# A change to a kernel

A Trainium2 kernel in Tile for eight cores. Each change is traced through the code before it is run; then its result is given, and at the end why.

## The inputs

From the reference program:

~~~python
D_MODEL = 1024
BATCH = 1
SEQ = 1024
DEPTH = 1
D_A = 2 * D_MODEL
CHUNK = 128
G_A = D_A // 128
N_HEADS_B = 8
HEAD_DIM_B = 128
D_B = N_HEADS_B * HEAD_DIM_B
PATTERNS = ((128, 1), (512, 4), (2048, 16))
N_SIDE = 64
BLK = 64
NEG = -1e30
EPS = 1e-6
SPLIT_WIDTHS = (D_A, D_A, D_A, D_B, D_B, D_B, D_B, D_MODEL, D_MODEL)
N_IN = sum(SPLIT_WIDTHS)
SPLIT_OFFS = tuple(int(o) for o in np.cumsum(SPLIT_WIDTHS)[:-1])
kernel_name = "hybrid_gmlp_dilated_attn_encoder"
_first_inputs = setup_float32
_narrow_inputs = setup_float32
_drawn_inputs = setup_float32
def setup_float32(seed: int = 0) -> dict:
    key = jax.random.key(0)
    ks = jax.random.split(key, 14)
    f32 = jnp.float32
    nrm = lambda k, shape, scale: jax.random.normal(k, shape, f32) * scale
    return {
        "x": jax.random.normal(ks[0], (BATCH, SEQ, D_MODEL), f32),
        "w_in": nrm(ks[1], (DEPTH, D_MODEL, N_IN), D_MODEL ** -0.5),
        "b_gate": nrm(ks[2], (DEPTH, 2 * D_MODEL), 0.02),
        "g_pre": 1.0 + nrm(ks[3], (DEPTH, D_MODEL), 0.02),
        "g_post": 1.0 + nrm(ks[4], (DEPTH, D_MODEL), 0.02),
        "sgu_ln_g": 1.0 + nrm(ks[5], (DEPTH, D_A), 0.02),
        "sgu_ln_b": nrm(ks[6], (DEPTH, D_A), 0.02),
        "w_spatial": nrm(ks[7], (DEPTH, G_A, CHUNK, CHUNK), CHUNK ** -0.5),
        "b_spatial": 1.0 + nrm(ks[8], (DEPTH, G_A, CHUNK), 0.1),
        "w_proj_a": nrm(ks[9], (DEPTH, D_A, D_MODEL), D_A ** -0.5),
        "w_proj_b": nrm(ks[10], (DEPTH, D_B, D_MODEL), D_B ** -0.5),
        "w_out": nrm(ks[11], (DEPTH, D_MODEL, D_MODEL), D_MODEL ** -0.5),
    }
def setup_float32(seed=0):
    import zlib
    import numpy as np
    out = dict(_first_inputs(seed))
    spreads = {}
    factors = {}
    for name, (base, spread) in spreads.items():
        noise = np.random.default_rng([zlib.crc32(name.encode()), seed]).standard_normal(out[name].shape)
        drawn = base * np.exp(spread * noise) if base else spread * noise
        out[name] = __import__('jax').numpy.asarray(drawn.astype(out[name].dtype))
    for name, factor in factors.items():
        out[name] = (out[name] * factor).astype(out[name].dtype)
    return out
def setup_float32(seed=0):
    out = dict(_narrow_inputs(seed))
    wider = {'b_gate': 11.25, 'g_post': 4.57, 'sgu_ln_g': 6.56, 'sgu_ln_b': 6.38}
    for name, times in wider.items():
        mean = out[name].mean()
        out[name] = (mean + times * (out[name] - mean)).astype(out[name].dtype)
    return out
def setup_float32(seed=0):
    import zlib
    import numpy as np
    out = dict(_drawn_inputs(seed))
    spreads = {}
    factors = {}
    for name, (base, spread) in spreads.items():
        noise = np.random.default_rng([zlib.crc32(name.encode()), seed]).standard_normal(out[name].shape)
        drawn = base * np.exp(spread * noise) if base else spread * noise
        out[name] = __import__('jax').numpy.asarray(drawn.astype(out[name].dtype))
    for name, factor in factors.items():
        out[name] = (out[name] * factor).astype(out[name].dtype)
    return out
def setup_inputs():
    return {k: jnp.asarray(v).astype(jnp.bfloat16) for k, v in setup_float32(0).items()}
~~~

## The kernel

This version passes the check below.

~~~python
import math
import numpy as np
import concourse.bass as bass
from concourse import mybir
from concourse.kernels.custom_comms.operand import DstId, remote_transfer
from concourse.libnrt import (
    PhysicalAddress,
    get_dma_mask_from_physical,
    logical_to_physical_core_id,
)
from concourse.kernels.custom_comms.mesh import (
    tile_mesh_allgather_device,
    tile_mesh_alltoall_device,
)
BF = mybir.dt.bfloat16
F32 = mybir.dt.float32
AF = mybir.ActivationFunctionType
OP = mybir.AluOpType
GROUPS = [list(range(8))]
D, S, NH = 1024, 1024, 8
DA = 2048
EPS = 1e-6
TW = 1920
ET = mybir.EngineType
def input_shard_spec():
    a8 = ("core_a", "core_b", "hbm")
    return {
        "sgu_ln_g": (None, a8),
        "sgu_ln_b": (None, a8),
        "w_spatial": (None, a8, None, None),
        "b_spatial": (None, a8, None),
    }
def bias_tables():
    z = np.arange(-1023, 1024)
    d = np.abs(z)
    cnt = (
        (d <= 64).astype(np.float64)
        + ((d % 4 == 0) & (d <= 256))
        + ((d % 16 == 0) & (d <= 1024))
    )
    out = np.empty((NH, 128, TW), np.float32)
    idx = np.arange(TW)[None, :] - 896 - np.arange(128)[:, None] + 1023
    for h in range(NH):
        slope = 2.0 ** (-8.0 * (h + 1) / NH)
        with np.errstate(divide="ignore"):
            f = np.where(cnt > 0, -slope * d + np.log(np.maximum(cnt, 1)), -1e30)
        out[h] = f.astype(np.float32)[np.clip(idx, 0, 2046)]
    return out
def rank0_route(arm):
    rank = arm.logical % 8
    dst = logical_to_physical_core_id(arm.logical - rank, arm.node_id_4, trn_type="TRN2")
    pa = PhysicalAddress.from_phys(dst)
    return rank, pa.rid, pa.pnc, get_dma_mask_from_physical(arm.pa.phys, dst)
def kernel(tc, ins, outs):
    nc = tc.nc
    V, A, P, T, SP = nc.vector, nc.scalar, nc.gpsimd, nc.tensor, nc.sync
    x = ins["x"][0]
    w_in = ins["w_in"][0]
    out = outs[0][0]
    tabs = nc.inline_tensor(bias_tables(), name="attn_bias")
    ident = nc.inline_tensor(np.eye(128, dtype=np.float32), name="ident")
    pid = nc.partition_id()
    with (
        tc.sbuf_pool(name="c", bufs=1) as c,
        tc.sbuf_pool(name="w2", bufs=2) as w2,
        tc.sbuf_pool(name="w3", bufs=3) as w3,
        tc.psum_pool(name="mm", bufs=4) as pm,
        tc.psum_pool(name="ps", bufs=2) as pss,
        tc.manual_schedule(engines={ET.PE, ET.Activation, ET.DVE}),
    ):
        A.preload_act_table_set("natural_log_exp_and_others")
        idf = c.tile([128, 128], F32, name="idf")
        A.dma_start(idf[:], ident[:, :])
        xall = c.tile([128, 8, 1024], BF, name="xall", tag="xall")
        xs = [xall[:, b, :] for b in range(8)]
        wi = w_in.rearrange("(p k) n -> p k n", p=128)
        def wload(name, off, width, **kw):
            t = c.tile([128, 4, 2, width], BF, name=name, **kw)
            SP.dma_start(t[:].rearrange("p j e n -> p (j e) n"), wi[:, :, bass.ds(pid * width + off, width)])
            return t
        def xload(b):
            SP.dma_start(xs[b], x[128 * b:128 * (b + 1), :])
        xload(0)
        g_pre = c.tile([128, 1024], BF, name="g_pre", tag="gpost")
        SP.dma_start(g_pre[:], ins["g_pre"][0:1, :].broadcast_to([128, 1024]))
        xload(1)
        w_va = wload("w_va", DA, 256)
        for b in range(2, 8):
            xload(b)
        w_u = wload("w_u", 0, 256)
        w_qk = c.tile([128, 2, 4, 2, 128], BF, name="w_qk")
        w_vz = c.tile([128, 2, 4, 2, 128], BF, name="w_vz")
        w_q, w_k, w_vb, w_zb = w_qk[:, 0], w_qk[:, 1], w_vz[:, 0], w_vz[:, 1]
        def hload(t, o):
            SP.dma_start(t.rearrange("p j e n -> p (j e) n"), wi[:, :, bass.ds(pid * 128 + 3 * DA + 1024 * o, 128)])
        hload(w_k, 1)
        hload(w_q, 0)
        hload(w_vb, 2)
        bias = c.tile([128, TW], F32, name="bias")
        SP.dma_start(bias[:], tabs[bass.ds(pid, 1), :, :].rearrange("o p x -> (o p) x"))
        w_z = wload("w_z", 2 * DA, 256)
        hload(w_zb, 3)
        ws = c.tile([128, 2, 128], BF, name="ws")
        SP.dma_start(ws[:], ins["w_spatial"][0].rearrange("g p q -> p g q"))
        bs = c.tile([1, 2, 128], BF, name="bs")
        SP.dma_start(bs[:], ins["b_spatial"][0:1, :, :])
        lng = c.tile([128, 256], BF, name="lng")
        SP.dma_start(lng[:], ins["sgu_ln_g"][0:1, :].broadcast_to([128, 256]))
        lnb = c.tile([128, 256], BF, name="lnb")
        SP.dma_start(lnb[:], ins["sgu_ln_b"][0:1, :].broadcast_to([128, 256]))
        bg = c.tile([128, 16], BF, name="bg")
        SP.dma_start(bg[:], ins["b_gate"][0].rearrange("(m p) -> p m", p=128), allow_slow_non_contiguous=True)
        w_gs, wpa, wpbs, wos = [], [], [], []
        def late(lst, name, tag, shape, src):
            t = c.tile(shape, BF, name=name, tag=tag)
            A.dma_start(t[:], src)
            lst.append(t)
        def ld_g(i):
            o = 3 * DA + 4 * 1024 + 512 * i
            late(w_gs, f"w_g{i}", f"w_g{i}", [128, 8, 512], wi[:, :, o:o + 512])
        def ld_pa(i):
            late(wpa, f"wpa{i}", f"wpa{i}", [128, 4, 1024], ins["w_proj_a"][0].rearrange("(k p) n -> p k n", p=128)[:, 4 * i:4 * i + 4, :])
        def ld_pb(i):
            late(wpbs, f"wpb{i}", ["w_va", "w_u", "w_qk", "w_z"][i], [128, 2, 1024],
                 ins["w_proj_b"][0].rearrange("(k p) n -> p k n", p=128)[:, 2 * i:2 * i + 2, :])
        def ld_o(i):
            late(wos, f"wo{i}", f"w_g{i}", [128, 4, 1024], ins["w_out"][0].rearrange("(k p) n -> p k n", p=128)[:, 4 * i:4 * i + 4, :])
        xown = c.tile([128, 1024], BF, name="xown")
        SP.dma_start(xown[:], x[bass.ds(pid * 128, 128), :])
        zero = c.tile([128, 512], BF, name="zero")
        V.memset(zero[:], 0.0)
        epsc = c.tile([128, 1], F32, name="epsc")
        V.memset(epsc[:], EPS)
        lhalf = c.tile([128, 1], F32, name="lhalf")
        V.memset(lhalf[:], math.log(0.5))
        ones = c.tile([1, 128], BF, name="ones")
        V.memset(ones[:], 1.0)
        bgh = c.tile([128, 16], F32, name="bgh")
        P.tensor_scalar(bgh[:], bg[:], 0.5, None, OP.mult)
        idb = c.tile([128, 128], BF, name="idb")
        P.tensor_copy(idb[:], idf[:])
        pw = pm.tile([128, 512], F32, name="mm")
        for i in range(11):
            T.matmul(pw[:], zero[:, 0:128], zero[:], start=True, stop=True)
        xT = c.tile([128, 4, 1024, 2], BF, name="xT")
        xTf = xT[:].rearrange("p j t e -> p j (t e)").bitcast(F32)
        vg = c.tile([128, 8, 256], BF, name="vg")
        vb = c.tile([128, 8, 128], BF, name="vb")
        st = c.tile([128, 8, 2], F32, name="st")
        junk = c.tile([128, 1024], BF, name="junk", tag="ya")
        junk2 = c.tile([128, 1024], BF, name="junk2", tag="yaT")
        ss = c.tile([128, 8], F32, name="ss")
        rr = c.tile([128, 8], F32, name="rr")
        def sumsq(b, eng):
            if eng is V:
                V.tensor_tensor_reduce(junk2[:], xs[b], xs[b], 1.0, 0.0, OP.mult, OP.add, ss[:, b:b + 1])
            else:
                A.activation(junk[:], xs[b], AF.Square, accum_out=ss[:, b:b + 1])
        def rms(lo, hi):
            A.activation(rr[:, lo:hi], ss[:, lo:hi], AF.Ln, bias=epsc[:], scale=1.0 / D)
            A.activation(rr[:, lo:hi], rr[:, lo:hi], AF.Exp, scale=-0.5)
        xn, pt = {}, {}
        def gmul(b, eng):
            xn[b] = w3.tile([128, 1024], BF, name=f"xn{b % 2}")
            eng.tensor_tensor(xn[b][:], xs[b], g_pre[:], OP.mult)
        def trans(b):
            V.tensor_scalar(xn[b][:], xn[b][:], rr[:, b:b + 1], None, OP.mult)
            pt[b] = pss.tile([128, 4, 128], F32, name="big")
            for j in range(4):
                T.transpose(pt[b][:, j, :], xn[b][:].bitcast(F32).rearrange("t (p j) -> t j p", j=4)[:, j, :], idf[:])
        def evac(b, eng):
            o = xTf[:, :, 128 * b:128 * (b + 1)]
            if eng is V:
                V.tensor_copy(o, pt[b][:])
            else:
                A.copy(o, pt[b][:])
        pvs = {}
        def v_a(b):
            if b % 2 == 0:
                pvs[b // 2] = pm.tile([128, 2, 256], F32, name="mm")
            pv = pvs[b // 2][:, b % 2, :]
            for j in range(4):
                for e in range(2):
                    T.matmul(pv, xT[:, j, 128 * b:128 * (b + 1), e], w_va[:, j, e, :],
                             start=(b % 2 == 0 and j + e == 0), stop=(j + e == 4), skip_group_check=True)
        def v_out(i):
            A.activation(vg[:, 2 * i:2 * i + 2, :], pvs[i][:], AF.Gelu_apprx_tanh)
        def v_stat(b):
            s6 = w2.tile([128, 6], F32, name="s6")
            V.bn_stats(s6[:], vg[:, b, :])
            V.bn_aggr(st[:, b, :], s6[:])
        sumsq(0, A)
        rms(0, 1)
        gmul(0, V)
        trans(0)
        evac(0, V)
        sumsq(1, A)
        rms(1, 2)
        gmul(1, V)
        gmul(3, P)
        v_a(0)
        trans(1)
        evac(1, V)
        sumsq(2, A)
        rms(2, 3)
        gmul(2, V)
        gmul(5, P)
        v_a(1)
        trans(2)
        evac(2, V)
        sumsq(3, A)
        sumsq(4, V)
        rms(3, 5)
        trans(3)
        v_a(2)
        evac(3, V)
        gmul(4, V)
        gmul(7, P)
        sumsq(5, A)
        rms(5, 6)
        trans(4)
        v_a(3)
        evac(4, V)
        trans(5)
        v_a(4)
        evac(5, V)
        gmul(6, V)
        sumsq(6, A)
        sumsq(7, A)
        rms(6, 8)
        trans(6)
        v_a(5)
        evac(6, V)
        trans(7)
        v_a(6)
        evac(7, V)
        v_a(7)
        for i in range(4):
            v_out(i)
            v_stat(2 * i)
            v_stat(2 * i + 1)
        m2 = c.tile([128, 8], F32, name="m2")
        V.tensor_tensor(m2[:], st[:, :, 0], st[:, :, 0], OP.mult)
        V.tensor_tensor(st[:, :, 1], st[:, :, 1], m2[:], OP.add)
        sta = c.tile([128, 8, 16], F32, name="sta")
        tile_mesh_allgather_device(
            tc, sta[:], st[:].rearrange("p b s -> p (b s)"), "R p f -> S p R f", replica_groups=GROUPS
        )
        xTo = c.tile([128, 4, 128, 2], BF, name="xTo")
        V.tensor_copy(
            xTo[:].rearrange("p j t e -> p j (t e)"),
            xT[:].rearrange("p j t e -> p j (t e)")[:, :, bass.ds(pid * 256, 256)],
        )
        def proj(w, m, h):
            p = pm.tile([128, 512], F32, name="mm")
            for j in range(4):
                for e in range(2):
                    T.matmul(
                        p[:], w[:, j, e, 128 * m:128 * (m + 1)], xT[:, j, 512 * h:512 * (h + 1), e],
                        start=(j + e == 0), stop=(j == 3 and e == 1),
                    )
            return p
        uz = c.tile([128, 2, 1024], BF, name="uz")
        zb = c.tile([128, 1024], BF, name="zb")
        for m in range(2):
            for h in range(2):
                p = proj(w_u, m, h)
                A.activation(uz[:, m, 512 * h:512 * (h + 1)], p[:], AF.Gelu_apprx_tanh)
                ld_g(2 * m + h)
        sum2 = c.tile([128, 16], F32, name="sum2")
        V.tensor_reduce(sum2[:], sta[:].rearrange("p r f -> p f r"), axis=mybir.AxisListType.X, op=OP.add)
        V.tensor_scalar(sum2[:], sum2[:], 0.125, None, OP.mult)
        mv = sum2[:].rearrange("p (b s) -> p b s", s=2)
        var = c.tile([128, 8], F32, name="var")
        V.tensor_tensor(var[:], mv[:, :, 0], mv[:, :, 0], OP.mult)
        V.tensor_tensor(var[:], mv[:, :, 1], var[:], OP.subtract)
        V.tensor_scalar(var[:], var[:], 0.0, EPS, OP.max, OP.add)
        A.preload_act_table_set("natural_log_exp_and_others")
        rstd = c.tile([128, 8], F32, name="rstd")
        A.activation(rstd[:], var[:], AF.Ln)
        A.activation(rstd[:], rstd[:], AF.Exp, scale=-0.5)
        for b in range(8):
            V.tensor_scalar(vg[:, b, :], vg[:, b, :], mv[:, b, 0:1], rstd[:, b:b + 1], OP.subtract, OP.mult)
        V.tensor_tensor(vg[:], vg[:], lng[:].unsqueeze(1).broadcast_to([128, 8, 256]), OP.mult)
        V.tensor_tensor(vg[:], vg[:], lnb[:].unsqueeze(1).broadcast_to([128, 8, 256]), OP.add)
        wsT = c.tile([128, 2, 128], BF, name="wsT")
        for g in range(2):
            p = pm.tile([128, 128], BF, name="mm")
            T.transpose(p[:], ws[:, g, :], idb[:])
            V.tensor_copy(wsT[:, g, :], p[:])
        qT = c.tile([128, 1024], BF, name="qT")
        kT = c.tile([128, 1024], BF, name="kT")
        for h in range(2):
            p = proj(w_k, 0, h)
            A.copy(kT[:, 512 * h:512 * (h + 1)], p[:])
            ld_pa(h)
        for h in range(2):
            p = proj(w_q, 0, h)
            A.mul(qT[:, 512 * h:512 * (h + 1)], p[:], 128 ** -0.5)
            ld_pa(2 + h)
        A.preload_act_table_set("exp_and_others")
        PT = c.tile([128, 4, 1024, 2], BF, name="PT", tag="xall")
        pns = {}
        mns, prs, ls, sbs, pss_ = {}, {}, {}, {}, {}
        def scores(b):
            ps = pss_[b] = pss.tile([128, 1024], F32, name="big")
            for h in range(2):
                T.matmul(ps[:, 512 * h:512 * (h + 1)], qT[:, 128 * b:128 * (b + 1)], kT[:, 512 * h:512 * (h + 1)])
        def smax(b):
            ps = pss_[b]
            sb = w2.tile([128, 1024], F32, name="sb")
            mx = w2.tile([128, 1], F32, name="mx")
            o = 896 - 128 * b
            V.tensor_tensor_reduce(sb[:], ps[:], bias[:, o:o + 1024], -1.0, 3e38, OP.add, OP.min, mx[:])
            pr = prs[b] = w2.tile([128, 4, 128, 2], BF, name="pr")
            ls[b] = w2.tile([128, 1], F32, name="l")
            A.activation(
                pr[:].rearrange("p j k e -> p j e k"),
                sb[:].rearrange("p (j e k) -> p j e k", j=4, e=2),
                AF.Exp, bias=mx[:], scale=-1.0, accum_out=ls[b][:],
            )
        def snorm(b):
            rl = w2.tile([128, 1], F32, name="rl")
            V.reciprocal(rl[:], ls[b][:])
            pn = pns[b] = w2.tile([128, 1024], BF, name="pn")
            V.tensor_scalar(pn[:], prs[b][:].rearrange("p j k e -> p (j k e)"), rl[:], None, OP.mult)
        def vb_half(h):
            p = pm.tile([128, 4, 128], F32, name="mm")
            for q in range(4):
                b = 4 * h + q
                for j in range(4):
                    for e in range(2):
                        T.matmul(p[:, q, :], xT[:, j, 128 * b:128 * (b + 1), e], w_vb[:, j, e, :],
                                 start=(q + j + e == 0), stop=(j == 3 and e == 1), skip_group_check=True)
            V.tensor_copy(vb[:, 4 * h:4 * h + 4, :], p[:])
        def ptrans(b):
            pt = pm.tile([128, 4, 128], F32, name="mm")
            for j in range(4):
                T.transpose(pt[:, j, :], pns[b][:].bitcast(F32)[:, 128 * j:128 * (j + 1)], idf[:])
            A.copy(
                PT[:].rearrange("p j t e -> p j (t e)").bitcast(F32)[:, :, 128 * b:128 * (b + 1)], pt[:]
            )
        def silu2(dst, p):
            th = w2.tile([128, 512], BF, name="th")
            A.activation(th[:], p[:], AF.Tanh, scale=0.5)
            V.scalar_tensor_tensor(dst, th[:], 1.0, p[:], OP.add, OP.mult)
        def z_step(m, h):
            hs = slice(512 * h, 512 * (h + 1))
            p = proj(w_z, m, h)
            zs = w2.tile([128, 512], BF, name="zs")
            silu2(zs[:], p)
            V.tensor_tensor(uz[:, m, hs], uz[:, m, hs], zs[:], OP.mult)
        def zb_step(h):
            p = proj(w_zb, 0, h)
            silu2(zb[:, 512 * h:512 * (h + 1)], p)
        gate = c.tile([128, 16, 128], BF, name="gate")
        def g_step(m4):
            p = pm.tile([128, 4, 128], F32, name="mm")
            for mm in range(4):
                for j in range(4):
                    for e in range(2):
                        T.matmul(p[:, mm, :], w_gs[m4][:, 2 * j + e, 128 * mm:128 * (mm + 1)], xTo[:, j, :, e],
                                 start=(j + e == 0), stop=(j == 3 and e == 1))
            for mm in range(4):
                m = 4 * m4 + mm
                A.activation(gate[:, m, :], p[:, mm, :], AF.Tanh, bias=bgh[:, m:m + 1], scale=0.5)
        ya = c.tile([128, 8, 2, 128], BF, name="ya")
        yaT = c.tile([128, 8, 2, 128], BF, name="yaT")
        def sgu():
            for g in range(2):
                for h in range(2):
                    p = pm.tile([128, 512], F32, name="mm")
                    T.matmul(p[:].rearrange("p (r t) -> p r t", r=4), ones[:], bs[:, g, :].unsqueeze(1).broadcast_to([1, 4, 128]), start=True, stop=False, skip_group_check=True)
                    for q in range(4):
                        b = 4 * h + q
                        T.matmul(p[:, 128 * q:128 * (q + 1)], vg[:, b, 128 * g:128 * (g + 1)], wsT[:, g, :],
                                 start=False, stop=(q == 3), skip_group_check=True)
                    V.scalar_tensor_tensor(
                        ya[:, 4 * h:4 * h + 4, g, :], p[:].rearrange("p (b t) -> p b t", b=4), 0.5,
                        uz[:, g, 512 * h:512 * (h + 1)].rearrange("p (b t) -> p b t", b=4), OP.mult, OP.mult,
                    )
            tile_mesh_alltoall_device(
                tc, yaT[:].rearrange("p r i t -> p r (i t)"), ya[:].rearrange("p r i t -> p r (i t)"), replica_groups=GROUPS
            )
        fill = [lambda: z_step(0, 0), lambda: z_step(0, 1), lambda: z_step(1, 0), lambda: z_step(1, 1),
                lambda: zb_step(0), lambda: zb_step(1), lambda: g_step(0), lambda: g_step(1)]
        vb_half(0)
        scores(0)
        scores(1)
        vb_half(1)
        smax(0)
        for b in range(8):
            snorm(b)
            if b < 7:
                smax(b + 1)
            fill[b]()
            ptrans(b)
            if b < 6:
                scores(b + 2)
            if b < 3:
                ld_pb(b)
            if b == 4:
                sgu()
        ld_pb(3)
        gpost = c.tile([128, 1024], BF, name="gpost")
        A.dma_start(gpost[:], ins["g_post"][0:1, :].broadcast_to([128, 1024]))
        g_step(2)
        yb = c.tile([128, 1024], BF, name="yb")
        for h in range(2):
            p = pm.tile([128, 512], F32, name="mm")
            for j in range(4):
                for e in range(2):
                    T.matmul(p[:], vb[:, 2 * j + e, :], PT[:, j, 512 * h:512 * (h + 1), e],
                             start=(j + e == 0), stop=(j == 3 and e == 1))
            V.scalar_tensor_tensor(yb[:, 512 * h:512 * (h + 1)], p[:], 0.5, zb[:, 512 * h:512 * (h + 1)], OP.mult, OP.mult)
        ybT = c.tile([128, 8, 128], BF, name="ybT")
        tile_mesh_alltoall_device(
            tc, ybT[:], yb[:].rearrange("p (r t) -> p r t", r=8), replica_groups=GROUPS
        )
        g_step(3)
        ld_o(0)
        ld_o(1)
        A.preload_act_table_set("natural_log_exp_and_others")
        mT = c.tile([128, 8, 128], BF, name="mT")
        ta = c.tile([128, 8, 128], F32, name="ta", tag="f4")
        psA = pss.tile([128, 8, 128], F32, name="big")
        psB = pss.tile([128, 8, 128], F32, name="big")
        for m in range(8):
            for k in range(16):
                T.matmul(psA[:, m, :], wpa[k // 4][:, k % 4, 128 * m:128 * (m + 1)], yaT[:, k // 2, k % 2, :], start=(k == 0), stop=(k == 15))
            if m % 4 == 3:
                q = slice(m - 3, m + 1)
                V.scalar_tensor_tensor(ta[:, q, :], gate[:, q, :], 1.0, psA[:, q, :], OP.add, OP.mult)
        for m in range(8):
            for k in range(8):
                T.matmul(psB[:, m, :], wpbs[k // 2][:, k % 2, 128 * m:128 * (m + 1)], ybT[:, k, :], start=(k == 0), stop=(k == 7))
            if m % 4 == 3:
                q = slice(m - 3, m + 1)
                tb = w2.tile([128, 4, 128], F32, name="tb", tag="sb")
                V.scalar_tensor_tensor(tb[:], gate[:, 8 + m - 3:8 + m + 1, :], 1.0, psB[:, q, :], OP.add, OP.mult)
                V.tensor_tensor(mT[:, q, :], ta[:, q, :], tb[:], OP.add)
        po = [pm.tile([128, 512], F32, name="mm") for h in range(2)]
        junk3 = c.tile([128, 1024], BF, name="junk3", tag="ya")
        s2 = c.tile([128, 2], F32, name="s2")
        yg = c.tile([128, 1024], F32, name="yg", tag="f4")
        for h in range(2):
            hs = slice(512 * h, 512 * (h + 1))
            for k in range(8):
                T.matmul(po[h][:], mT[:, k, :], wos[k // 4][:, k % 4, hs], start=(k == 0), stop=(k == 7))
            A.activation(junk3[:, hs], po[h][:], AF.Square, accum_out=s2[:, h:h + 1])
            V.tensor_tensor(yg[:, hs], po[h][:], gpost[:, hs], OP.mult)
        sq = c.tile([128, 1], F32, name="sq")
        V.tensor_tensor(sq[:], s2[:, 0:1], s2[:, 1:2], OP.add)
        A.activation(sq[:], sq[:], AF.Ln, bias=epsc[:], scale=0.25 / D)
        A.activation(sq[:], sq[:], AF.Exp, bias=lhalf[:], scale=-0.5)
        fin = c.tile([128, 1024], BF, name="fin")
        allo = c.tile([128, 8, 1024], BF, name="allo", tag="xall")
        for h in range(2):
            hs = slice(512 * h, 512 * (h + 1))
            V.scalar_tensor_tensor(fin[:, hs], yg[:, hs], sq[:], xown[:, hs], OP.mult, OP.add)
        with tc.collective(replica_groups=GROUPS, shared_outs=[allo[:]], sems=2) as cc:
            for arm in tc.SwitchCoreId([ET.Pool], n=256):
                rank, rid, pnc, mask = rank0_route(arm)
                if rank == 0:
                    cc.wait_entry_barrier(synchronizes=[allo[:]])
                    total = sum(
                        bin(get_dma_mask_from_physical(
                            logical_to_physical_core_id(arm.logical + r, arm.node_id_4, trn_type="TRN2"), arm.pa.phys
                        )).count("1")
                        for r in range(1, 8)
                    )
                    for h in range(2):
                        cc.wait_inc(cc.sems[h], total, acquire=[allo[:, 1:, 512 * h:512 * (h + 1)]])
                else:
                    for h in range(2):
                        hs = slice(512 * h, 512 * (h + 1))
                        cc.remote_dma_fused([
                            remote_transfer(
                                dst_ids=[DstId(rid=rid, pnc=pnc)], dma_engine_mask=mask, remote_sem=cc.sems[h].sem,
                                src=fin[:, hs], dst=allo[:, rank, hs],
                            )
                        ])
        SP.dma_start(out[0:128, :], fin[:])
        with tc.If(pid == 0):
            for h in range(2):
                hs = slice(512 * h, 512 * (h + 1))
                SP.dma_start(out.rearrange("(r p) f -> p r f", p=128)[:, 1:, hs], allo[:, 1:, hs])
~~~

## The check

Each version is built for the chip and then run in the instruction-level simulator with its race detector on. The run must end, and the outputs must be finite and agree with the reference within bounds. A version can fail by a data race, a semaphore race, a deadlock, NaN or inf, wrong values, a read of memory that it has not written, or a refusal by the build. The simulator fills memory that was never written with NaN and refuses most reads of bytes that still belong to an earlier tile. Tile gives a tile its slot at its first write; tiles of one tag take their slots in the order in which the code first writes them, while other ready work may be reordered; a deadlock over slots is found when the kernel is built.

## Change 1, to the kernel above

~~~diff
--- before.py
+++ after.py
@@ -148,17 +148,12 @@
         vb = c.tile([128, 8, 128], BF, name="vb")
         st = c.tile([128, 8, 2], F32, name="st")
         junk = c.tile([128, 1024], BF, name="junk", tag="ya")
-        junk2 = c.tile([128, 1024], BF, name="junk2", tag="yaT")
         ss = c.tile([128, 8], F32, name="ss")
         rr = c.tile([128, 8], F32, name="rr")
-        def sumsq(b, eng):
-            if eng is V:
-                V.tensor_tensor_reduce(junk2[:], xs[b], xs[b], 1.0, 0.0, OP.mult, OP.add, ss[:, b:b + 1])
-            else:
-                A.activation(junk[:], xs[b], AF.Square, accum_out=ss[:, b:b + 1])
-        def rms(lo, hi):
-            A.activation(rr[:, lo:hi], ss[:, lo:hi], AF.Ln, bias=epsc[:], scale=1.0 / D)
-            A.activation(rr[:, lo:hi], rr[:, lo:hi], AF.Exp, scale=-0.5)
+        def rms(b):
+            A.activation(junk[:], xs[b], AF.Square, accum_out=ss[:, b:b + 1])
+            A.activation(rr[:, b:b + 1], ss[:, b:b + 1], AF.Ln, bias=epsc[:], scale=1.0 / D)
+            A.activation(rr[:, b:b + 1], rr[:, b:b + 1], AF.Exp, scale=-0.5)
         xn, pt = {}, {}
         def gmul(b, eng):
             xn[b] = w3.tile([128, 1024], BF, name=f"xn{b % 2}")
@@ -189,51 +184,23 @@
             s6 = w2.tile([128, 6], F32, name="s6")
             V.bn_stats(s6[:], vg[:, b, :])
             V.bn_aggr(st[:, b, :], s6[:])
-        sumsq(0, A)
-        rms(0, 1)
+        for b in range(8):
+            rms(b)
+        for b in (3, 5, 7):
+            gmul(b, P)
         gmul(0, V)
         trans(0)
         evac(0, V)
-        sumsq(1, A)
-        rms(1, 2)
-        gmul(1, V)
-        gmul(3, P)
         v_a(0)
-        trans(1)
-        evac(1, V)
-        sumsq(2, A)
-        rms(2, 3)
-        gmul(2, V)
-        gmul(5, P)
-        v_a(1)
-        trans(2)
-        evac(2, V)
-        sumsq(3, A)
-        sumsq(4, V)
-        rms(3, 5)
-        trans(3)
-        v_a(2)
-        evac(3, V)
-        gmul(4, V)
-        gmul(7, P)
-        sumsq(5, A)
-        rms(5, 6)
-        trans(4)
-        v_a(3)
-        evac(4, V)
-        trans(5)
-        v_a(4)
-        evac(5, V)
-        gmul(6, V)
-        sumsq(6, A)
-        sumsq(7, A)
-        rms(6, 8)
-        trans(6)
-        v_a(5)
-        evac(6, V)
-        trans(7)
-        v_a(6)
-        evac(7, V)
+        for b in range(1, 8):
+            if b % 2 == 0 or b == 1:
+                gmul(b, V)
+            trans(b)
+            evac(b, V)
+            if b >= 3:
+                v_a(b - 1)
+            if b < 2:
+                v_a(b)
         v_a(7)
         for i in range(4):
             v_out(i)
@@ -340,19 +307,21 @@
             A.copy(
                 PT[:].rearrange("p j t e -> p j (t e)").bitcast(F32)[:, :, 128 * b:128 * (b + 1)], pt[:]
             )
-        def silu2(dst, p):
-            th = w2.tile([128, 512], BF, name="th")
-            A.activation(th[:], p[:], AF.Tanh, scale=0.5)
-            V.scalar_tensor_tensor(dst, th[:], 1.0, p[:], OP.add, OP.mult)
         def z_step(m, h):
             hs = slice(512 * h, 512 * (h + 1))
             p = proj(w_z, m, h)
-            zs = w2.tile([128, 512], BF, name="zs")
-            silu2(zs[:], p)
-            V.tensor_tensor(uz[:, m, hs], uz[:, m, hs], zs[:], OP.mult)
+            th = w2.tile([128, 512], BF, name="th")
+            A.activation(th[:], p[:], AF.Tanh, scale=0.5)
+            def rest():
+                zs = w2.tile([128, 512], BF, name="zs")
+                V.scalar_tensor_tensor(zs[:], th[:], 1.0, p[:], OP.add, OP.mult)
+                V.tensor_tensor(uz[:, m, hs], uz[:, m, hs], zs[:], OP.mult)
+            return rest
         def zb_step(h):
             p = proj(w_zb, 0, h)
-            silu2(zb[:, 512 * h:512 * (h + 1)], p)
+            th = w2.tile([128, 512], BF, name="th")
+            A.activation(th[:], p[:], AF.Tanh, scale=0.5)
+            return lambda: V.scalar_tensor_tensor(zb[:, 512 * h:512 * (h + 1)], th[:], 1.0, p[:], OP.add, OP.mult)
         gate = c.tile([128, 16, 128], BF, name="gate")
         def g_step(m4):
             p = pm.tile([128, 4, 128], F32, name="mm")
@@ -389,17 +358,22 @@
         scores(1)
         vb_half(1)
         smax(0)
+        snorm(0)
+        rest = None
         for b in range(8):
-            snorm(b)
             if b < 7:
                 smax(b + 1)
-            fill[b]()
+            if rest:
+                rest()
+            if b < 7:
+                snorm(b + 1)
             ptrans(b)
+            rest = fill[b]()
             if b < 6:
                 scores(b + 2)
             if b < 3:
                 ld_pb(b)
-            if b == 4:
+            if b == 5:
                 sgu()
         ld_pb(3)
         gpost = c.tile([128, 1024], BF, name="gpost")
@@ -423,30 +397,34 @@
         A.preload_act_table_set("natural_log_exp_and_others")
         mT = c.tile([128, 8, 128], BF, name="mT")
         ta = c.tile([128, 8, 128], F32, name="ta", tag="f4")
-        psA = pss.tile([128, 8, 128], F32, name="big")
-        psB = pss.tile([128, 8, 128], F32, name="big")
-        for m in range(8):
-            for k in range(16):
-                T.matmul(psA[:, m, :], wpa[k // 4][:, k % 4, 128 * m:128 * (m + 1)], yaT[:, k // 2, k % 2, :], start=(k == 0), stop=(k == 15))
-            if m % 4 == 3:
-                q = slice(m - 3, m + 1)
-                V.scalar_tensor_tensor(ta[:, q, :], gate[:, q, :], 1.0, psA[:, q, :], OP.add, OP.mult)
-        for m in range(8):
-            for k in range(8):
-                T.matmul(psB[:, m, :], wpbs[k // 2][:, k % 2, 128 * m:128 * (m + 1)], ybT[:, k, :], start=(k == 0), stop=(k == 7))
-            if m % 4 == 3:
-                q = slice(m - 3, m + 1)
-                tb = w2.tile([128, 4, 128], F32, name="tb", tag="sb")
-                V.scalar_tensor_tensor(tb[:], gate[:, 8 + m - 3:8 + m + 1, :], 1.0, psB[:, q, :], OP.add, OP.mult)
-                V.tensor_tensor(mT[:, q, :], ta[:, q, :], tb[:], OP.add)
-        po = [pm.tile([128, 512], F32, name="mm") for h in range(2)]
+        for h in range(2):
+            q = slice(4 * h, 4 * h + 4)
+            psA = pm.tile([128, 4, 128], F32, name="mm")
+            for m in range(4):
+                o = 128 * (4 * h + m)
+                for k in range(16):
+                    T.matmul(psA[:, m, :], wpa[k // 4][:, k % 4, o:o + 128], yaT[:, k // 2, k % 2, :], start=(k == 0), stop=(k == 15))
+            V.scalar_tensor_tensor(ta[:, q, :], gate[:, q, :], 1.0, psA[:], OP.add, OP.mult)
+        for h in range(2):
+            q = slice(4 * h, 4 * h + 4)
+            psB = pm.tile([128, 4, 128], F32, name="mm")
+            for m in range(4):
+                o = 128 * (4 * h + m)
+                for k in range(8):
+                    T.matmul(psB[:, m, :], wpbs[k // 2][:, k % 2, o:o + 128], ybT[:, k, :], start=(k == 0), stop=(k == 7))
+            tb = w2.tile([128, 4, 128], F32, name="tb", tag="sb")
+            V.scalar_tensor_tensor(tb[:], gate[:, 8 + 4 * h:12 + 4 * h, :], 1.0, psB[:], OP.add, OP.mult)
+            V.tensor_tensor(mT[:, q, :], ta[:, q, :], tb[:], OP.add)
+        po = [pss.tile([128, 512], F32, name="big") for h in range(2)]
         junk3 = c.tile([128, 1024], BF, name="junk3", tag="ya")
         s2 = c.tile([128, 2], F32, name="s2")
         yg = c.tile([128, 1024], F32, name="yg", tag="f4")
+        for kk in range(2):
+            for h in range(2):
+                for k in range(4 * kk, 4 * kk + 4):
+                    T.matmul(po[h][:], mT[:, k, :], wos[k // 4][:, k % 4, 512 * h:512 * (h + 1)], start=(k == 0), stop=(k == 7))
         for h in range(2):
             hs = slice(512 * h, 512 * (h + 1))
-            for k in range(8):
-                T.matmul(po[h][:], mT[:, k, :], wos[k // 4][:, k % 4, hs], start=(k == 0), stop=(k == 7))
             A.activation(junk3[:, hs], po[h][:], AF.Square, accum_out=s2[:, h:h + 1])
             V.tensor_tensor(yg[:, hs], po[h][:], gpost[:, hs], OP.mult)
         sq = c.tile([128, 1], F32, name="sq")
~~~

### Trace

1. The diff, in order.
   - Hunk 1: drops `junk2` (tag `yaT`) and `sumsq`. `rms(b)` now does Square, Ln and Exp on ScalarE per block, touching `junk`, `ss[:, b]` and `rr[:, b]`.
   - Hunk 2: prologue order. Eight `rms(b)` come first, then `gmul` 3, 5, 7 on Pool, then `gmul(0, V)` and a loop. It touches the `xn0`/`xn1` tags of `w3`, the `big` banks and `pvs`.
   - Hunk 3: `z_step` and `zb_step` return their VectorE tail as a closure. `th`, `zs` and an `mm` bank live longer.
   - Hunk 4: attention loop. `snorm(b + 1)` moves before `ptrans(b)`, `fill[b]` after it, and `sgu` to trip 5.
   - Hunk 5: psA and psB become half-sized `mm` tiles, `po` becomes `big` tiles, and the output matmuls run kk-major.

2. `rms(b)`. Each call writes `junk`, accumulates into `ss[:, b:b + 1]`, then `rr[:, b:b + 1]` is written by Ln and rewritten by Exp. All of it is on ScalarE, and Tile adds the read-after-write waits. `epsc` is written by `V.memset` earlier in the code. `trans(b)` reads `rr[:, b:b + 1]`, and every column 0..7 is written before it. `junk2` has no remaining reader: its only writer was `sumsq`, which is gone. `yaT` simply gets its tag to itself. Nothing fails here.

3. Coverage of the prologue loop. Trip 1: `gmul(1, V)`, `trans(1)`, `evac(1)`, `v_a(1)`. Trip 2: `gmul(2, V)`, `trans(2)`, `evac(2)`. Trip 3: `trans(3)`, `evac(3)`, `v_a(2)`. Trip 7: `trans(7)`, `evac(7)`, `v_a(6)`, and afterwards `v_a(7)`. Every block is multiplied, transposed and projected once. `v_a` runs 0,1,2..7, so the even call with `start` comes before its odd partner in each bank. As the Trainium skill's PSUM page says, a starting matmul clears the written-bits of the whole bank, so the even half must lead, and it does.

4. Slots of `xn`. The line is `xn[b] = w3.tile([128, 1024], BF, name=f"xn{b % 2}")`, with `w3` at `bufs=3`. No tag is given, so the name separates the even tiles from the odd ones, as `name="mm"` does for the PSUM tiles. Tag `xn0` holds blocks 0, 2, 4, 6 and tag `xn1` holds 1, 3, 5, 7: four tiles over three slots each.

5. Even tag by hand. First writes come in the order 0, 2, 4, 6, all on VectorE. `gmul(0)` takes slot 0, `gmul(2)` slot 1, `gmul(4)` slot 2. `gmul(6)` needs slot 0, freed once the transposes of `trans(0)` have read `xn[0]`. Those precede `gmul(6)` on every queue, so this tag drains.

6. Odd tag by hand. The code now reads `for b in (3, 5, 7): gmul(b, P)` before the loop in which `gmul(1, V)` stands. First writes therefore come in the order 3, 5, 7, 1. Block 3 takes slot 0, block 5 slot 1, block 7 slot 2. Block 1 is fourth and needs one of these released.

7. Who releases them? `xn[3]` is last read by the `T.transpose` calls in `trans(3)`, after `V.tensor_scalar(xn[3][:], ...)` on VectorE. `xn[5]` and `xn[7]` are released by `trans(5)` and `trans(7)`. All three stand in trips 3, 5 and 7, after trip 1.

8. Can VectorE reach `trans(3)` before `gmul(1, V)`? The block is under `tc.manual_schedule(engines={ET.PE, ET.Activation, ET.DVE})`, so VectorE keeps the code's order: `gmul(0)`, `trans(0)`, `evac(0)`, `gmul(1)`, `trans(1)`, ..., `trans(3)`. `gmul(1)` is the first write of `xn[1]` and waits for a slot, while every release sits behind it on VectorE and on TensorE.

9. Could Pool write fewer than three tiles first? Pool is not in the manual set, so its work may move, but tiles of one tag are first written in code order, and block 1 is last of the four. The three Pool multiplies need only `xs[3]`, `xs[5]`, `xs[7]` and `g_pre`, so they proceed and fill the tag. The old order was 1, 3, 5, 7, where the tile needing reuse was block 7 and its slot came from `trans(1)`, already past. The cycle is new: `xn[1]` waits for the release of `xn[3]`, which waits for `trans(3)`, which waits behind `gmul(1)`.

10. The deferred closures. The bank of `z_step` at trip b is read by `rest()` at trip b+1, and `ptrans(b + 1)` takes one more of four `mm` slots. `rest` for trip 3 runs at trip 4, so `uz` is complete before `sgu()` at trip 5. The `zb` tail of trip 5 runs at trip 6, after `sgu`, holding one slot while `sgu` cycles through the others; its own VectorE reads free those. `fill[6]` and `fill[7]` return None, so no tail is lost.

11. `snorm(b + 1)` ahead of `ptrans(b)`: two `pn` tiles are live at once over two slots, and `pn[b - 1]` was freed by the previous trip's `ptrans`. `ls` and `prs` for b+1 are written by `smax(b + 1)` earlier in the same trip.

12. Tail. `po` uses two `big` slots, each group in its own bank, so kk-major interleaving clears no other group's bits. psA and psB write four column ranges in turn, with each group finished before the next one starts, and the sums are read only after all four. Indices `8 + 4 * h:12 + 4 * h` cover gate rows 8..15.

13. Weighing. The later hunks give finite, ordered work as far as the printed lines show. The `xn1` slot cycle is certain on every schedule and sits in the prologue. A cycle over slots is found when the kernel is built, so the forecast is a deadlock reported there.

Verdict before the run: it deadlocks (chance of passing: 3 in 100).

### Result

The version deadlocked.

~~~text
concourse.bass_interp.DeadlockException: Deadlock detected!
Tile xn1_237 (needed by I-238, InstTensorTensor from kernel.py::160) is waiting for a slot of tag 'xn1' (without tag= or offset=, a tile's tag is its name) of pool 'w3' (bufs=3); all of that tag's slots are held by xn1_213, xn1_215, xn1_217.
If the tiles on a line above must be live at the same time, raise bufs= for their tag or give some of them another tag.
Core 0, ins I-239, InstTensorScalarPtr from kernel.py::162 deadlocked waiting for instruction I-238, InstTensorTensor from kernel.py::160 to complete in instruction I-239
Core 0, ins I-241, InstMatmult from kernel.py::165 deadlocked waiting for instruction I-239, InstTensorScalarPtr from kernel.py::162 to complete in instruction I-241
Core 0, ins I-242, InstMatmult from kernel.py::165 deadlocked waiting for instruction I-239, InstTensorScalarPtr from kernel.py::162 to complete in instruction I-242
Core 0, ins I-242, InstMatmult from kernel.py::165 deadlocked waiting for instruction I-241, InstMatmult from kernel.py::165 to start in instruction I-242
Core 0, ins I-243, InstMatmult from kernel.py::165 deadlocked waiting for instruction I-242, InstMatmult from kernel.py::165 to start in instruction I-243
Core 0, ins I-244, InstMatmult from kernel.py::165 deadlocked waiting for instruction I-243, In
~~~

## Trying a fix

Steps 6 to 9 found this. `xn1_237` is block 1's tile, needed by I-238, `gmul(1, V)`; `xn1_213`, `xn1_215` and `xn1_217` are Pool's blocks 3, 5 and 7. Separate tags by writing engine leave Pool three tiles for three slots, without extra buffers.

~~~diff
--- before.py
+++ after.py
@@ -157,5 +157,5 @@
         xn, pt = {}, {}
         def gmul(b, eng):
-            xn[b] = w3.tile([128, 1024], BF, name=f"xn{b % 2}")
+            xn[b] = w3.tile([128, 1024], BF, name="xn0" if eng is V else "xn1")
             eng.tensor_tensor(xn[b][:], xs[b], g_pre[:], OP.mult)
         def trans(b):
~~~

Tag `xn1` now holds blocks 3, 5 and 7 and never reuses a slot. Tag `xn0` holds 0, 1, 2, 4 and 6: block 4 needs the slot of block 0 and block 6 that of block 1, both released by earlier transposes. Space stays at six buffers. The main risk is a hidden fault in the deferred tails, where `sgu` runs with one `mm` slot held; three remain, so a pass is likely. Chance of passing: 91 in 100.

The patched version passed the check.

The run confirms that `xn0` for VectorE's multiplies and `xn1` for Pool's break the cycle, and that nothing behind it fails the check; the patched version was not run on a chip. The patch cures the fault, for the check, and keeps Pool's early multiplies. Block 4, which had a slot of its own before, now reuses block 0's. No other printed place needs mending. The deferred tails passed only together, so no single hunk is proven.

## Why change 1 failed

The rule that decides the case is that tiles of one tag are first written in code order; it is part of the stated check. The fixed order of VectorE and TensorE comes from `tc.manual_schedule` in the code. Before the change, `gmul(1, V)` stood ahead of `gmul(3, P)`, and `trans(1)` ahead of `gmul(7, P)`, so block 1 needed no reuse and the fourth odd tile found a release already in the code before it.

On a chip. The build stops while the instructions are being ordered, so no program exists and nothing reaches a chip.

The trace in hindsight. The cause was right, and steps 6 to 9 decided it. Step 1 is wrong that `zs` lives longer: it is made, written and last read inside `rest()`, and only `th` and the `mm` bank are held over to the next trip. The forecast of a deadlock reported at the build was borne out. The doubts weighed in steps 10 to 12 are settled for the check, since the patched version passed with those hunks unchanged.

To carry over. When the first writes of a tag's tiles change places in the code, list them in the new order and check, for every tile beyond `bufs`, that the release it needs does not itself wait behind that tile's first write, given the engines kept in code order.
